# A change to a kernel

A Trainium2 kernel in Tile for eight cores. Each change is traced through the code before it is run; then its result is given, and at the end why.

## The inputs

From the reference program:

~~~python
D_MODEL = 1024
BATCH = 1
SEQ = 256
DEPTH = 2
DEC_BATCH = 1
DEC_SEQ = 256
PAST_LEN = 128
GRID_W = 64
HEAD_DIM = 64
A_HEADS = D_MODEL // 256
A_V_DIM = 2 * HEAD_DIM
A_WIDTH = A_HEADS * A_V_DIM
B_HEADS = D_MODEL // 128
B_WIDTH = B_HEADS * HEAD_DIM
AB_IN = 3 * A_WIDTH + 3 * B_WIDTH
C_HEADS = D_MODEL // HEAD_DIM
C_KV_HEADS = C_HEADS // 4
C_GROUP = C_HEADS // C_KV_HEADS
C_IN = (C_HEADS + 2 * C_KV_HEADS) * HEAD_DIM
ROPE_AXIS_DIM = HEAD_DIM // 2
ROPE_THETA = 10000.0
NA_ROWS_MAX = 8
NA_COLS = 16
Q_BLOCK = 128
D_FF = 2816
NORM_EPS = 1e-6
N_EVEN = (DEPTH + 1) // 2
N_ODD = DEPTH // 2
kernel_name = 'hybrid_diff_na_axial_gqa_macaron_encoder'
~~~

The reference program's inputs, by name, type and shape, before any split over the cores:

~~~text
x_prompt: bfloat16 [1, 256, 1024]
x_sample: bfloat16 [1, 256, 1024]
ffn1_norm: bfloat16 [2, 1024]
ffn1_w_gate: bfloat16 [2, 1024, 2816]
ffn1_w_up: bfloat16 [2, 1024, 2816]
ffn1_w_down: bfloat16 [2, 2816, 1024]
mix_norm: bfloat16 [2, 1024]
ab_w_in: bfloat16 [1, 1024, 3072]
ab_w_out: bfloat16 [1, 1024, 1024]
a_q_norm: bfloat16 [1, 64]
a_k_norm: bfloat16 [1, 64]
a_lambda_q1: bfloat16 [1, 64]
a_lambda_k1: bfloat16 [1, 64]
a_lambda_q2: bfloat16 [1, 64]
a_lambda_k2: bfloat16 [1, 64]
a_sub_norm: bfloat16 [1, 128]
b_q_norm: bfloat16 [1, 64]
b_k_norm: bfloat16 [1, 64]
b_rpb: bfloat16 [1, 8, 15, 31]
c_w_in: bfloat16 [1, 1024, 1536]
c_w_out: bfloat16 [1, 1024, 1024]
c_q_norm: bfloat16 [1, 64]
c_k_norm: bfloat16 [1, 64]
ffn2_norm: bfloat16 [2, 1024]
ffn2_w_gate: bfloat16 [2, 1024, 2816]
ffn2_w_up: bfloat16 [2, 1024, 2816]
ffn2_w_down: bfloat16 [2, 2816, 1024]
final_norm: bfloat16 [2, 1024]
~~~

## The kernel

This version passes the check below. Lines that stand in the diff are not repeated here, as marked.

~~~python
import math
from contextlib import ExitStack
import ml_dtypes
import numpy as np
import concourse.bass as bass
from concourse import mybir
BF = mybir.dt.bfloat16
H16 = mybir.dt.float16
F32 = mybir.dt.float32
F32R = mybir.dt.float32r
ALU = mybir.AluOpType
ACTF = mybir.ActivationFunctionType
AX = mybir.AxisListType
ENG = mybir.EngineType
GROUPS = [list(range(8))]
D, T, NK, TOK = 1024, 256, 8, 32
FF = 352
EPS = 1e-6
ALL = ("core_a", "core_b", "hbm")
KT = [(0, 128), (128, 128), (256, 96)]
def input_shard_spec():
    return {
        "ffn1_w_gate": (None, None, ALL),
        "ffn1_w_up": (None, None, ALL),
        "ffn1_w_down": (None, ALL, None),
        "ffn2_w_gate": (None, None, ALL),
        "ffn2_w_up": (None, None, ALL),
        "ffn2_w_down": (None, ALL, None),
        "b_rpb": (None, ALL, None, None),
        "c_w_out": (None, ALL, None),
    }
def _tables():
    ident = np.eye(128, dtype=np.float32)
    ones = np.full((128, 128), 1.0 / D, np.float32)
    blk = np.zeros((128, 128), np.float32)
    blk[:64, :64] = 1.0 / 64
    blk[64:, 64:] = 1.0 / 64
    ones128 = np.full((128, 128), 1.0 / 128, np.float32)
    rot = np.zeros((128, 128), np.float32)
    for m in range(128):
        if m % 32 < 16:
            rot[m + 16, m] = -1.0
        else:
            rot[m - 16, m] = 1.0
    c = np.arange(64)
    start = np.clip(c - 8, 0, 48)
# ... lines 47 to 53 stand in the diff
    inv = (10000.0 ** (-np.arange(0, 32, 2, dtype=np.float32) / 32)).astype(np.float32)
    pos = np.where((d // 32 == 0)[:, None], (t // 64)[None, :], (t % 64)[None, :]).astype(np.float32)
    ang = pos * inv[d % 16][:, None]
    cs = np.concatenate([np.cos(ang), np.sin(ang)], axis=1)
    alibi = np.zeros((8, 128, T), np.float32)
    for r in range(8):
        slope = 2.0 ** (-8.0 * (r // 2 + 1) / 4)
# ... lines 61 to 77 stand in the diff
        wp = es.enter_context(tc.sbuf_pool(name="wp", bufs=1))
        sb = es.enter_context(tc.sbuf_pool(name="sb", bufs=1))
        ps = es.enter_context(tc.psum_pool(name="ps", bufs=1))
        dr = es.enter_context(tc.tile_pool(name="dr", bufs=1, space=bass.MemoryType.DRAM))
        def psum(shape, tag, dt=F32):
            return ps.tile(shape, dt, name=tag, tag=tag, bufs={"gu": 3, "dn": 4, "ms": 1}[tag])
        nc.scalar.preload_act_table_set("natural_log_exp_and_others")
        xnames = ("x_prompt", "x_sample")
# ... lines 86 to 111 stand in the diff
            return t[:, 0 : NK * 2 * FF].rearrange("p (k c) -> p k c", k=NK), t[:, NK * 2 * FF : NW].rearrange("p (k c) -> p k c", k=3)
        def load_ffn(t, f, l, parts=1):
            g, d = ffn_views(t)
            step = NK // parts
            for a in range(parts):
                sl = slice(a * step, (a + 1) * step)
                for j, nm in enumerate(("gate", "up")):
                    src = ins[f"ffn{f}_w_{nm}"][l, :, :].rearrange("(k p) c -> p k c", p=128)
                    nc.sync.dma_start(out=g[:, sl, j * FF : (j + 1) * FF], in_=src[:, sl, :])
            src = ins[f"ffn{f}_w_down"][l, :, :]
            nc.sync.dma_start(out=d[:, 0:2, :], in_=src[0:256, :].rearrange("(k p) c -> p k c", p=128))
            nc.sync.dma_start(out=d[0:96, 2, :], in_=src[256:352, :])
            wgu[f, l], wdn[f, l] = g, d
        stg = wp.tile([128, NW], BF, name="stg", tag="stg")
        big = wp.tile([128, NW], F32R, name="big", tag="big")
        load_ffn(stg, 1, 0, parts=4)
        sg_, sd_ = ffn_views(stg)
# ... lines 129 to 134 stand in the diff
        pid64 = pid_sp * 64
        wab = wp.tile([128, NK, 576], BF, name="wab")
        abw = ins["ab_w_in"][0, :, :].rearrange("(k p) c -> p k c", p=128)
        alibi = wp.tile([128, T], BF, name="alibi_sb")
# ... lines 139 to 145 stand in the diff
            nc.sync.dma_start(out=wabo[64:128, 1, :], in_=ins["ab_w_out"][0, bass.ds(pid64 + 512, 64), :])
        late = {}
        def load_late():
            t = wp.tile([128, 2 * NW], BF, name="late", tag="big")
            o = NW
            wc = t[:, o : o + NK * 320].rearrange("p (k c) -> p k c", k=NK)
            o += NK * 320
            cw = ins["c_w_in"][0, :, :].rearrange("(k p) c -> p k c", p=128)
            hk = (pid_sp // 2) * 64
            for dst, off, n in ((0, pid_sp * 128, 128), (128, hk + 1024, 64), (192, hk + 1024, 64), (256, hk + 1280, 64)):
                nc.sync.dma_start(out=wc[:, :, dst : dst + n], in_=cw[:, :, bass.ds(off, n)])
            late["wc"] = wc
# ... lines 158 to 174 stand in the diff
            nc.vector.tensor_scalar(gq[:, 2:3], gains[:, 68:69], 0.125, None, ALU.mult)
            nc.vector.tensor_scalar(gq[:, 3:4], gains[:, 70:71], 0.8, None, ALU.mult)
        def gcol(kind, l):
            return {"ffn1": 0, "mix": 16, "ffn2": 32, "final": 48}[kind] + l * 8
        def gain(kind, l):
            c0 = gcol(kind, l)
            return gains[:, c0 : c0 + 8].unsqueeze(2).to_broadcast([128, 8, TOK])
        neglam = wp.tile([128, 1], F32, name="neglam")
        bbias = wp.tile([128, 2, 256], BF, name="bbias")
        def load_params():
            lamr = wp.tile([128, 4, 64], BF, name="lamr")
            for i, nm in enumerate(("a_lambda_q1", "a_lambda_k1", "a_lambda_q2", "a_lambda_k2")):
                nc.sync.dma_start(out=lamr[:, i, :], in_=ins[nm][:, :].to_broadcast([128, 64]))
            rp = wp.tile([7, 128], BF, name="rp")
            nc.gpsimd.memset(rp[:], 0.0)
            nc.sync.dma_start(out=rp[:, 49:80], in_=ins["b_rpb"][0, 0, 4:11, :])
            rpd = dr.tile([7, 64 * 128], BF, name="rpd")
            nc.sync.dma_start(out=rpd[:, :].rearrange("r (c n) -> r c n", c=64), in_=rp[:, :].unsqueeze(1).to_broadcast([7, 64, 128]))
            braw = wp.tile([128, 2, 4, 64], BF, name="braw")
            base = rpd[:, :]
            for i in range(2):
                for q2 in range(2):
                    src = bass.AP(tensor=base.tensor, offset=base.offset + (3 - 2 * i - q2) * 8192 + 64, ap=[[127, 64], [8192, 4], [1, 64]])
                    nc.sync.dma_start(out=braw[q2 * 64 : (q2 + 1) * 64, i, :, :], in_=src)
            return lamr, braw
        def make_params(lamr, braw):
            lamp = wp.tile([128, 2, 64], F32, name="lamp")
            lams = wp.tile([128, 2], F32, name="lams")
            for i in range(2):
                nc.vector.tensor_tensor(lamp[:, i, :], lamr[:, 2 * i, :], lamr[:, 2 * i + 1, :], ALU.mult)
            nc.vector.tensor_reduce(lams[:], lamp[:], AX.X, ALU.add)
            lame = wp.tile([128, 2], F32, name="lame")
            nc.scalar.activation(lame[:], lams[:], ACTF.Exp)
            nc.vector.scalar_tensor_tensor(neglam[:], lame[:, 1:2], -0.2, lame[:, 0:1], ALU.add, ALU.subtract)
            btmp = wp.tile([128, 8, 64], BF, name="btmp")
            nc.vector.tensor_tensor(btmp[:], braw[:].rearrange("p i r c -> p (i r) c"), m01.unsqueeze(1).to_broadcast([128, 8, 64]), ALU.mult)
            nc.vector.tensor_tensor(bbias[:].rearrange("p i (r c) -> p (i r) c", c=64), btmp[:], mneg.unsqueeze(1).to_broadcast([128, 8, 64]), ALU.add)
        def zeros(shape, nm, dt=H16):
            z = wp.tile(shape, dt, name=nm)
            nc.gpsimd.memset(z[:], 0.0)
            return z
        xs = [None, None]
        def make_x(s):
            xp = psum([128, NK, TOK], "ms", BF)
            for k in range(NK):
                nc.tensor.transpose(xp[:, k, :], x_own[s][:, k * 128 : (k + 1) * 128], ident[0:TOK, 0:TOK])
            x = sb.tile([128, NK, TOK], F32, name=f"x{s}", bufs=2)
            nc.vector.tensor_copy(x[:], xp[:])
            xs[s] = x
        def rsqrt(out, p):
            nc.scalar.activation(out, p, ACTF.Ln, bias=epst[:])
            nc.scalar.activation(out, out, ACTF.Exp, scale=-0.5)
        def first_h(s):
            ssq = sb.tile([128, 2], F32, name=f"ssq{s}")
            junk = sb.tile([128, 2, D], BF, name="junk", tag="hV")
            for i in range(2):
                nc.scalar.activation(junk[:, i, :], x_tok[s][:, i, :], ACTF.Square, accum_out=ssq[:, i : i + 1])
            r = sb.tile([128, 2], F32, name=f"r1{s}")
            nc.scalar.activation(r[:], ssq[:], ACTF.Ln, bias=epst[:], scale=1.0 / D)
            nc.scalar.activation(r[:], r[:], ACTF.Exp, scale=-0.5)
            dg = sb.tile([128, 2, 2, 128], H16, name=f"dg{s}")
# ... lines 236 to 241 stand in the diff
                p = psum([128, 2, T], "dn")
                n = 0
                for kk in range(2):
                    k = 2 * b + kk
                    for i in range(2):
                        for hl in range(2):
                            nc.tensor.matmul(p[:, kk, i * 128 : (i + 1) * 128], x_tok[s][:, i, k * 128 : (k + 1) * 128], dg[:, i, hl, :], start=n == 0, stop=n == 7, skip_group_check=True)
                            n += 1
                if b % 2 == 0:
                    nc.vector.tensor_tensor(hT[:, 2 * b : 2 * b + 2, :], p[:], gains[:, g0 + 2 * b : g0 + 2 * b + 2].unsqueeze(2).to_broadcast([128, 2, T]), ALU.mult)
                else:
                    for kk in range(2):
                        k = 2 * b + kk
                        nc.scalar.activation(hT[:, k, :], p[:, kk, :], ACTF.Copy, scale=gains[:, g0 + k : g0 + k + 1])
            return hT
        def rstd(x, s):
            sq = sb.tile([128, NK, TOK], F32R, name=f"sq{s}")
            nc.scalar.activation(sq[:], x[:], ACTF.Square)
            p = psum([128, TOK], "ms")
            for k in range(NK):
                nc.tensor.matmul(p[:], ones, sq[:, k, :], start=k == 0, stop=k == NK - 1)
            r = sb.tile([128, TOK], F32, name=f"r{s}")
            rsqrt(r[:], p[:])
            return r
        def bc(r):
            return r[:].unsqueeze(1).to_broadcast([128, NK, TOK])
        def norm(x, kind, l, s, dt=H16):
            xg = sb.tile([128, NK, TOK], F32, name=f"xg{s}")
            r = rstd(x, s)
            nc.vector.tensor_tensor(xg[:], x[:], gain(kind, l), ALU.mult)
            h = sb.tile([128, NK, TOK], dt, name=f"h{s}{dt}", bufs=2 if dt == F32 else 1)
            nc.vector.tensor_tensor(h[:], xg[:], bc(r), ALU.mult)
            return h
        def norm_hl(x, kind, l, s):
            h32 = norm(x, kind, l, s, F32)
            h = sb.tile([128, 2, NK, TOK], H16, name=f"hhl{s}")
            nc.scalar.copy(h[:, 0], h32[:])
            nc.vector.tensor_tensor(h[:, 1], h32[:], h[:, 0], ALU.subtract)
            return h
        def allgather(h, s, hl=False):
            n = NK * (2 if hl else 1)
            hT = sb.tile([128, 8, n, TOK], H16, name=f"hT{s}_{n}", tag=f"hT{s}")
            src = h[:].rearrange("p a k t -> p (a k) t") if hl else h[:]
            with tc.collective(replica_groups=GROUPS, shared_outs=[hT[:]], sems=1, stream=f"ag{s}") as cc:
                inc = cc.remote_dma_broadcast_einops(hT[:], src, remote_sem=cc.sems[0], repeat="R p k t -> S p R k t")
                cc.wait_inc(cc.sems[0], inc, acquire=[hT[:]])
            return hT
        def reduce_scatter(part, s):
            d = sb.tile([128, NK * TOK], part.dtype, name=f"d{s}{part.dtype}")
            with tc.collective(replica_groups=GROUPS, shared_outs=[d[:]], shared_ins=[part[:]], sems=1, stream=f"rs{s}") as cc:
                inc = cc.remote_dma_broadcast_einops(d[:], part[:], remote_sem=cc.sems[0], reduce="R p S f -> S p f", op=ALU.add)
                cc.wait_inc(cc.sems[0], inc, acquire=[d[:]], acquire_for_writing=[part[:]])
            return d
        def residual(s, d, coef):
            x = sb.tile([128, NK, TOK], F32, name=f"x{s}", bufs=2)
            nc.vector.scalar_tensor_tensor(x[:].rearrange("p k t -> p (k t)"), d[:], coef, xs[s][:].rearrange("p k t -> p (k t)"), ALU.mult, ALU.add)
            xs[s] = x
        def evacuate(part, pt, j):
            o = part[:].rearrange("p s (k t) -> p k s t", t=TOK)[:, 2 * j : 2 * j + 2, :, :]
            i = pt[:].rearrange("p k (s t) -> p k s t", t=TOK)
            for k in range(2):
                if j % 2 == 0:
# ... lines 304 to 310 stand in the diff
            for ki, (w, mv) in enumerate(kparts):
                for m in range(NK):
# ... lines 313 to 363 stand in the diff
            for a in range(2):
                dst = hV[:, 4 * a : 4 * a + 4, :].rearrange("p k (r t) -> p k r t", t=TOK)
                src = hT[:].rearrange("p r k t -> p k r t")[:, 4 * a : 4 * a + 4]
                nc.vector.tensor_copy(dst, src)
            return hV
        def softmax_prob(sp, n, nm):
            tg = {"A": "0", "B": "1", "C": nm[-1]}[nm[0]] + nm[1]
            mx = sb.tile([128, n], F32, name=f"mx{nm}", tag=f"mx{tg}")
            nc.vector.tensor_reduce(mx[:], sp, AX.X, ALU.max, negate=True)
            P = sb.tile([128, n, T], H16, name=f"P{nm}", tag=f"P{tg}")
            den = sb.tile([128, n], F32, name=f"den{nm}", tag=f"den{tg}")
            for i in range(n):
                nc.scalar.activation(P[:, i, :], sp[:, i, :], ACTF.Exp, bias=mx[:, i : i + 1], accum_out=den[:, i : i + 1])
            rd = sb.tile([128, n], F32, name=f"rd{nm}", tag=f"rd{tg}")
            nc.vector.reciprocal(rd[:], den[:])
            return P, rd
        def head_rstd(p, n, nm):
            w = n * T
            flat = p[:].rearrange("p a t -> p (a t)")
            tg = nm[0].replace("c", "a")
            sq = sb.tile([128, w], F32R, name=f"hsq{nm}", tag="hsq" + tg)
            nc.scalar.activation(sq[:], flat, ACTF.Square)
            ss = psum([128, w], "dn")
            nc.tensor.matmul(ss[:], blk, sq[:], start=True, stop=True)
            r = sb.tile([128, n, T], F32, name=f"hr{nm}", tag="hr" + tg)
            rsqrt(r[:].rearrange("p a t -> p (a t)"), ss[:])
            return r
        def mix_ab(s, hT, out):
            pa = psum([128, 2, T], "gu")
            for j in range(2):
                for k in range(2 * NK):
# ... lines 395 to 406 stand in the diff
            dyn = bass.ds(par_dv * 128, 128)
            for c in range(2):
                cs_ = slice(c * 64, c * 64 + 64)
                nc.vector.scalar_tensor_tensor(qzA[cs_, c, :], pa[cs_, 0, dyn], gq[cs_, 0:1], ra[cs_, 0, dyn], ALU.mult, ALU.mult)
            kA = sb.tile([128, T], F32, name="kA")
            nc.vector.scalar_tensor_tensor(kA[:], pa[:, 1, :], gains[:, 65:66], ra[:, 1, :], ALU.mult, ALU.mult)
            kB = sb.tile([128, T], F32, name="kB")
            nc.vector.scalar_tensor_tensor(kB[:], pb[:, 0, :], gains[:, 67:68], rb[:, 0, :], ALU.mult, ALU.mult)
            nc.vector.scalar_tensor_tensor(qzB[64:128, :], pb[0:64, 0, :], gq[0:64, 1:2], rb[0:64, 0, :], ALU.mult, ALU.mult)
            v = sb.tile([128, 2, 192], H16, name=f"v{s}")
            nc.scalar.copy(v[:], pv[:])
            sA = psum([128, 2, T], "dn")
            for c in range(2):
                nc.tensor.matmul(sA[:, c, :], qzA[:, c, :], kA[:], start=c == 0, stop=False, skip_group_check=True)
            for c in range(2):
                nc.tensor.matmul(sA[:, c, :], ident, alibi[:], start=False, stop=True, skip_group_check=True)
            sB = psum([128, 2, T], "dn")
            for i in range(2):
                nc.tensor.matmul(sB[:, i, :], qzB[:, i * 128 : (i + 1) * 128], kB[:], start=i == 0, stop=False, skip_group_check=True)
            for i in range(2):
                nc.tensor.matmul(sB[:, i, :], ident, bbias[:, i, :], start=False, stop=True, skip_group_check=True)
            PA, rdA = softmax_prob(sA, 2, f"A{s}")
            c1 = sb.tile([128, 1], F32, name=f"c1{s}")
            nc.vector.tensor_tensor(c1[:], rdA[:, 1:2], neglam[:], ALU.mult)
            t1 = sb.tile([128, T], F32, name="t1")
            nc.vector.tensor_scalar(t1[:], PA[:, 1, :], c1[:], None, ALU.mult)
            at = sb.tile([128, T], H16, name=f"at{s}")
            nc.vector.scalar_tensor_tensor(at[:], PA[:, 0, :], rdA[:, 0:1], t1[:], ALU.mult, ALU.add)
            PB, rdB = softmax_prob(sB, 2, f"B{s}")
            for i in range(2):
                nc.vector.tensor_scalar(PB[:, i, :], PB[:, i, :], rdB[:, i : i + 1], None, ALU.mult)
# ... lines 438 to 446 stand in the diff
            oA = psum([128, 128], "dn")
            for kt in range(2):
                nc.tensor.matmul(oA[:], v[:, kt, 0:128], pT[:, kt, 0:128], start=kt == 0, stop=kt == 1)
            oB = psum([128, T], "dn")
            for kt in range(2):
                nc.tensor.matmul(oB[:], v[:, kt, 64:192], pT[:, kt, 128:384], start=kt == 0, stop=kt == 1)
            sq = sb.tile([128, 128], F32R, name="osq")
            nc.scalar.activation(sq[:], oA[:], ACTF.Square)
            nc.scalar.copy(bT[s][64:128, :], oB[64:128, :])
            so = psum([128, 128], "ms")
            nc.tensor.matmul(so[:], ones128, sq[:], start=True, stop=True)
# ... lines 458 to 464 stand in the diff
            for j in range(2):
                for k in range(NK):
                    nc.tensor.matmul(pq[:, j, :], wc[:, k, j * 128 : (j + 1) * 128], hT[:, :, k, :], start=k == 0, stop=k == NK - 1)
            hV = token_major(s, hT)
            pv = psum([128, 2, 64], "gu")
            for i in range(2):
                for k in range(NK):
                    nc.tensor.matmul(pv[:, i, :], hV[:, k, i * 128 : (i + 1) * 128], wc[:, k, 256:320], start=k == 0, stop=k == NK - 1)
            yield
            r = head_rstd(pq, 2, f"c{s}")
            qg = sb.tile([128, 2, T], H16, name="qg")
            nc.scalar.activation(qg[:, 0, :], pq[:, 0, :], ACTF.Copy, scale=gq[:, 2:3])
            nc.scalar.activation(qg[:, 1, :], pq[:, 1, :], ACTF.Copy, scale=gains[:, 69:70])
            pr = psum([128, 2, T], "dn")
            nc.tensor.matmul(pr[:].rearrange("p a t -> p (a t)"), rot, qg[:].rearrange("p a t -> p (a t)"), start=True, stop=True)
            u1 = sb.tile([128, 2, T], F32, name="u1")
            nc.vector.tensor_tensor(u1[:], qg[:], cs[:, 0, :].unsqueeze(1).to_broadcast([128, 2, T]), ALU.mult)
            u2 = sb.tile([128, 2, T], F32, name="u2")
            nc.vector.tensor_tensor(u2[:], pr[:], cs[:, 1, :].unsqueeze(1).to_broadcast([128, 2, T]), ALU.mult)
            nc.vector.tensor_tensor(u1[:], u1[:], u2[:], ALU.add)
            kC = sb.tile([128, T], H16, name="kC")
            nc.vector.tensor_tensor(kC[:], u1[:, 1, :], r[:, 1, :], ALU.mult)
            for hd in range(2):
                hs = slice(hd * 64, hd * 64 + 64)
                nc.vector.tensor_tensor(qzC[s][hs, hd, :], u1[hs, 0, :], r[hs, 0, :], ALU.mult)
                nc.scalar.copy(vz[s][:, :, hd, hs], pv[:])
            Ps = []
            for hd in range(2):
                S = psum([128, 2, T], "dn")
                for i in range(2):
                    nc.tensor.matmul(S[:, i, :], qzC[s][:, hd, i * 128 : (i + 1) * 128], kC[:], start=True, stop=True)
                P, rd = softmax_prob(S, 2, f"C{s}{hd}")
                for i in range(2):
                    nc.vector.tensor_scalar(P[:, i, :], P[:, i, :], rd[:, i : i + 1], None, ALU.mult)
                Ps.append(P)
            yield
            tps = []
            for hd in range(2):
# ... lines 503 to 509 stand in the diff
                tps.append(pT)
            oT = sb.tile([128, T], H16, name=f"oT{s}")
            o = psum([128, T], "dn")
# ... lines 513 to 519 stand in the diff
            yp = psum([TOK, NK, 128], "gu", BF)
            for k in range(NK):
                nc.tensor.transpose(yp[:, k, :], y[:, k, :], ident)
            ys = sb.tile([TOK, D], BF, name=f"ys{s}")
            nc.vector.tensor_copy(ys[:, 0:512], yp[:].rearrange("t k d -> t (k d)")[:, 0:512])
            nc.scalar.copy(ys[:, 512:1024], yp[:].rearrange("t k d -> t (k d)")[:, 512:1024])
            yo = wp.tile([TOK, 8, D], BF, name=f"yo{s}", tag=("stg", "w11")[s])
            with tc.collective(replica_groups=GROUPS, shared_outs=[yo[:]], sems=1, stream=f"ag{s}") as cc:
                inc = cc.remote_dma_broadcast_einops(yo[:], ys[:], remote_sem=cc.sems[0], repeat="R t d -> S t R d")
                cc.wait_inc(cc.sems[0], inc, acquire=[yo[:]])
# ... lines 530 to 536 stand in the diff
                if stage == "mix":
                    yield from (mix_ab if l == 0 else mix_c)(s, hT, out)
                else:
                    yield from ffn(s, hT, int(stage[3]), l, out)
                part, coef = out[0]
                d = reduce_scatter(part, s)
                hook(s, n)
                yield
                if n == 5:
                    finish(s, d, coef)
                    return
                residual(s, d, coef)
                nxt, nl = STAGES[n + 1]
                if (stage, l) == ("ffn2", 0):
                    xs[s] = norm(xs[s], "final", 0, s, F32)
                if (nxt, nl) == ("mix", 0):
                    hT = allgather(norm_hl(xs[s], nxt, nl, s), s, hl=True)
                else:
                    hT = allgather(norm(xs[s], nxt, nl, s), s)
                yield
        def hook(s, n):
            if (s, n) == (0, 0):
                make_params(*praw)
            if (s, n) == (1, 0):
                load_late()
        aT = [zeros([128, T], f"aT{s}") for s in range(2)]
        bT = [zeros([128, T], f"bT{s}") for s in range(2)]
        qzA = zeros([128, 2, 128], "qzA", F32)
# ... lines 565 to 597 stand in the diff
~~~

## The check

Each version is built for the chip and then run in the instruction-level simulator with its race detector on. The run must end, and the outputs must be finite and agree with the reference within bounds. A version can fail by a data race, a semaphore race, a deadlock, NaN or inf, wrong values, a read of memory that it has not written, or a refusal by the build. The simulator fills memory that was never written with NaN and refuses most reads of bytes that still belong to an earlier tile. Tile gives a tile its slot at its first write; tiles of one tag take their slots in the order in which the code first writes them, while other ready work may be reordered; a deadlock over slots is found when the kernel is built.

## Change 1, to the kernel above

~~~diff
--- before.py
+++ after.py
@@ -47,7 +47,7 @@
     win = (c[None, :] >= start[:, None]) & (c[None, :] < start[:, None] + 16)
     m01 = np.tile(win.astype(np.float32), (2, 1))
     mneg = np.where(m01 > 0, 0.0, -1e30).astype(np.float32)
-    mats = np.concatenate([ident, ones, blk, ones128, rot, m01, mneg], axis=1)
+    mats = np.concatenate([ones, blk, ones128, rot, m01, mneg], axis=1)
     t = np.arange(T)
     p = np.arange(128)
     d = p % 64
@@ -61,17 +61,15 @@
         q = (r % 2) * 128 + np.arange(128)
         alibi[r] = -slope * np.abs(q[:, None] - t[None, :])
     bf = ml_dtypes.bfloat16
-    return mats.astype(bf), ident.astype(np.float16), cs.astype(np.float32), alibi.astype(bf)
+    ids = np.concatenate([ident.astype(bf).view(np.uint16), ident.astype(np.float16).view(np.uint16)], axis=1).view(bf)
+    late = np.concatenate([mats, cs], axis=1).astype(np.float32)
+    return ids, late, alibi.astype(bf)
 def kernel(tc, ins, outs):
     nc = tc.nc
-    mats_np, id16_np, cs_np, alibi_np = _tables()
-    mats_d = nc.inline_tensor(mats_np, name="mats")
-    id16_d = nc.inline_tensor(id16_np, name="id16")
-    cs_d = nc.inline_tensor(cs_np, name="cs")
+    ids_np, late_np, alibi_np = _tables()
+    ids_d = nc.inline_tensor(ids_np, name="ids")
+    late_d = nc.inline_tensor(late_np, name="latec")
     alibi_d = nc.inline_tensor(alibi_np, name="alibi")
-    pid_sp = nc.sync.partition_id()
-    pid_dv = nc.vector.partition_id()
-    par_dv = pid_dv % 2
     es = ExitStack()
     with es:
         es.enter_context(tc.manual_schedule(engines={ENG.PE, ENG.Activation, ENG.DVE, ENG.SP}))
@@ -86,26 +84,13 @@
         x_tok = [sb.tile([128, 2, D], BF, name=f"xtok{s}", tag=f"part{s}") for s in range(2)]
         x_own = [sb.tile([TOK, D], BF, name=f"xown{s}", tag=f"u{s + 1}") for s in range(2)]
         def load_x(s):
-            for i in range(2):
-                nc.sync.dma_start(out=x_tok[s][:, i, :], in_=ins[xnames[s]][0, i * 128 : (i + 1) * 128, :])
-        mats = wp.tile([128, 768], BF, name="mats_sb")
-        nc.scalar.dma_start(out=mats[:], in_=mats_d[:, :])
-        id16 = wp.tile([128, 128], H16, name="id16_sb")
-        nc.scalar.dma_start(out=id16[:], in_=id16_d[:, :])
-        ident, ones_b, blk_b, ones128_b, rot = (mats[:, i * 128 : (i + 1) * 128] for i in range(5))
-        m01, mneg = mats[:, 640:704], mats[:, 704:768]
-        matr = wp.tile([128, 384], F32R, name="matr")
-        nc.gpsimd.tensor_copy(matr[:], mats[:, 128:512])
-        ones, blk, ones128 = (matr[:, i * 128 : (i + 1) * 128] for i in range(3))
+            nc.sync.dma_start(out=x_tok[s][:], in_=ins[xnames[s]][0, :, :].rearrange("(i p) d -> p i d", p=128))
         load_x(0)
-        grow = wp.tile([96, 128], BF, name="grow")
-        nc.vector.memset(grow[:], 0.0)
-        for i, nm in enumerate(("ffn1_norm", "mix_norm", "ffn2_norm", "final_norm")):
-            nc.scalar.dma_start(out=grow[i * 16 : (i + 1) * 16, :], in_=ins[nm][:, :].rearrange("l (k p) -> (l k) p", p=128))
-        for i, nm in enumerate(("a_q_norm", "a_k_norm", "b_q_norm", "b_k_norm", "c_q_norm", "c_k_norm")):
-            for j in range(2):
-                nc.scalar.dma_start(out=grow[64 + i : 65 + i, j * 64 : (j + 1) * 64], in_=ins[nm][:, :])
-        nc.scalar.dma_start(out=grow[70:71, :], in_=ins["a_sub_norm"][:, :])
+        ids = wp.tile([128, 256], BF, name="ids_sb")
+        nc.scalar.dma_start(out=ids[:], in_=ids_d[:, :])
+        ident, id16 = ids[:, 0:128], ids[:, 128:256].bitcast(H16)
+        grow1 = wp.tile([16, 128], BF, name="grow1")
+        nc.scalar.dma_start(out=grow1[:], in_=ins["ffn1_norm"][:, :].rearrange("l (k p) -> (l k) p", p=128))
         wgu, wdn = {}, {}
         NW = NK * 2 * FF + 3 * D
         def ffn_views(t):
@@ -129,6 +114,18 @@
         bg_, bd_ = ffn_views(big)
         wgu[1, 0], wdn[1, 0] = bg_, bd_
         load_x(1)
+        latec = wp.tile([128, 640 + 512], F32, name="latec_sb")
+        nc.sync.dma_start(out=latec[:], in_=late_d[:, :])
+        cs = latec[:, 640:].rearrange("p (a t) -> p a t", a=2)
+        matb = wp.tile([128, 256], BF, name="matb")
+        nc.gpsimd.tensor_copy(matb[:], latec[:, 384:640])
+        rot, m01, mneg = matb[:, 0:128], matb[:, 128:192], matb[:, 192:256]
+        matr = wp.tile([128, 384], F32R, name="matr")
+        nc.gpsimd.tensor_copy(matr[:], latec[:, 0:384])
+        ones, blk, ones128 = (matr[:, i * 128 : (i + 1) * 128] for i in range(3))
+        pid_sp = nc.sync.partition_id()
+        pid_dv = nc.vector.partition_id()
+        par_dv = pid_dv % 2
         for s in range(2):
             nc.sync.dma_start(out=x_own[s][:], in_=ins[xnames[s]][0, bass.ds(pid_sp * TOK, TOK), :])
         head_sp = (pid_sp // 2) * 128
@@ -139,7 +136,7 @@
         wabo = wp.tile([128, 2, D], BF, name="wabo")
         nc.gpsimd.memset(wabo[0:64, 1, :], 0.0)
         def load_ab():
-            for dst, off, n in ((0, head_sp, 128), (128, head_sp + 512, 128), (256, pid64 + 1536, 64), (320, pid64 + 2048, 64), (384, head_sp + 1024, 128), (512, pid64 + 2560, 64)):
+            for dst, off, n in ((0, head_sp, 128), (128, head_sp + 512, 128), (448, pid64 + 1536, 64), (512, pid64 + 2048, 64), (256, head_sp + 1024, 128), (384, pid64 + 2560, 64)):
                 nc.sync.dma_start(out=wab[:, :, dst : dst + n], in_=abw[:, :, bass.ds(off, n)])
             nc.sync.dma_start(out=alibi[:], in_=alibi_d[bass.ds(pid_sp, 1), :, :].rearrange("o p t -> (o p) t"))
             nc.sync.dma_start(out=wabo[:, 0, :], in_=ins["ab_w_out"][0, bass.ds(head_sp, 128), :])
@@ -158,17 +155,24 @@
             late["wco"] = t[:, o : o + D]
             nc.sync.dma_start(out=late["wco"], in_=ins["c_w_out"][0, :, :])
             load_ffn(t[:, 0:NW], 2, 1)
-        cs = wp.tile([128, 2, T], F32, name="cs_sb")
+        grow2 = wp.tile([80, 128], BF, name="grow2")
+        nc.gpsimd.memset(grow2[:], 0.0)
+        def load_gains():
+            for i, nm in enumerate(("mix_norm", "ffn2_norm", "final_norm")):
+                nc.sync.dma_start(out=grow2[i * 16 : (i + 1) * 16, :], in_=ins[nm][:, :].rearrange("l (k p) -> (l k) p", p=128))
+            for i, nm in enumerate(("a_q_norm", "a_k_norm", "b_q_norm", "b_k_norm", "c_q_norm", "c_k_norm")):
+                nc.sync.dma_start(out=grow2[48 + i : 49 + i, :].rearrange("a (j c) -> a j c", j=2), in_=ins[nm][:, :].unsqueeze(1).to_broadcast([1, 2, 64]))
+            nc.sync.dma_start(out=grow2[54:55, :], in_=ins["a_sub_norm"][:, :])
         epst = wp.tile([128, 1], F32, name="epst")
         nc.vector.memset(epst[:], EPS)
         onet = wp.tile([128, 1], F32, name="onet")
         nc.vector.memset(onet[:], 1.0)
         gains = wp.tile([128, 96], F32, name="gains")
         gq = wp.tile([128, 4], F32, name="gq")
-        def make_gains():
-            gains_ps = psum([128, 96], "ms", BF)
-            nc.tensor.transpose(gains_ps[:], grow[:], ident[0:96, 0:96])
-            nc.vector.tensor_copy(gains[:], gains_ps[:])
+        def make_gains(g, c0, n):
+            gp = psum([128, n], "ms", BF)
+            nc.tensor.transpose(gp[:], g[:], ident[0:n, 0:n])
+            nc.vector.tensor_copy(gains[:, c0 : c0 + n], gp[:])
         def make_gq():
             nc.vector.tensor_scalar(gq[:, 0:1], gains[:, 64:65], 0.125, None, ALU.mult)
             nc.vector.tensor_scalar(gq[:, 1:2], gains[:, 66:67], 0.125, None, ALU.mult)
@@ -236,6 +240,7 @@
             for i in range(2):
                 nc.vector.tensor_scalar(dg[:, i, 0, :], ident, r[:, i : i + 1], None, ALU.mult)
                 nc.vector.scalar_tensor_tensor(dg[:, i, 1, :], ident, r[:, i : i + 1], dg[:, i, 0, :], ALU.mult, ALU.subtract)
+            yield
             hT = sb.tile([128, NK, T], F32R, name=f"hT{s}r", tag=f"hT{s}")
             g0 = gcol("ffn1", 0)
             for b in range(4):
@@ -304,7 +309,7 @@
                     nc.vector.tensor_copy(o[:, k], i[:, k])
                 else:
                     nc.scalar.copy(o[:, k], i[:, k])
-        def down(s, kparts, dt=H16):
+        def down(s, kparts, dt=H16, split=False):
             part = sb.tile([128, 8, NK * TOK], dt, name=f"part{s}{dt}", tag=f"part{s}")
             pts = [psum([128, 2, T], "dn") for _ in range(4)]
             n = len(kparts)
@@ -313,51 +318,57 @@
                     nc.tensor.matmul(pts[m // 2][:, m % 2, :], w[:, m * 128 : (m + 1) * 128], mv, start=ki == 0 and m % 2 == 0, stop=ki == n - 1, skip_group_check=True)
                     if ki == n - 1 and m % 2 == 1:
                         evacuate(part, pts[m // 2], m // 2)
+                if ki == 0 and split:
+                    yield
             return part
-        def swish(s, p, i, w, first):
-            th = sb.tile([128, T], F32, name=f"th{s}", bufs=2)
-            nc.scalar.activation(th[0:w, :], p[0:w, 0, :], ACTF.Exp, scale=-1.0)
-            nc.vector.tensor_scalar(th[0:w, :], th[0:w, :], 1e18, None, ALU.min)
-            nc.scalar.activation(th[0:w, :], th[0:w, :], ACTF.Ln, bias=onet[0:w, :])
-            nc.scalar.activation(th[0:w, :], th[0:w, :], ACTF.Exp, scale=-1.0)
-            sg = sb.tile([128, T], F32, name=f"sg{s}", bufs=2)
-            nc.vector.tensor_tensor(sg[0:w, :], th[0:w, :], p[0:w, 0, :], ALU.mult)
-            dt = F32R if first else H16
-            gt = sb.tile([128, T], dt, name=f"gt{s}_{i}{dt}", tag=f"gt{s}_{i}")
-            if first:
-                nc.vector.tensor_tensor(gt[0:w, :], sg[0:w, :], p[0:w, 1, :], ALU.mult)
-            else:
-                nc.vector.scalar_tensor_tensor(gt[0:w, :], sg[0:w, :], 0.0625, p[0:w, 1, :], ALU.mult, ALU.mult)
-            return gt
+        def swish(s, tiles, first):
+            ths, sgs, gts = {}, {}, {}
+            for i, p in tiles:
+                w = KT[i][1]
+                ths[i] = sb.tile([128, T], F32, name=f"th{s}_{i}", tag=f"th{s}_{i}")
+                nc.scalar.activation(ths[i][0:w, :], p[0:w, 0, :], ACTF.Exp, scale=-1.0)
+            for i, p in tiles:
+                w = KT[i][1]
+                nc.vector.tensor_scalar(ths[i][0:w, :], ths[i][0:w, :], 1e18, None, ALU.min)
+            for i, p in tiles:
+                w = KT[i][1]
+                nc.scalar.activation(ths[i][0:w, :], ths[i][0:w, :], ACTF.Ln, bias=onet[0:w, :])
+                nc.scalar.activation(ths[i][0:w, :], ths[i][0:w, :], ACTF.Exp, scale=-1.0)
+            for i, p in tiles:
+                w = KT[i][1]
+                sg = ths[i]
+                nc.vector.tensor_tensor(sg[0:w, :], ths[i][0:w, :], p[0:w, 0, :], ALU.mult)
+                dt = F32R if first else H16
+                gt = sb.tile([128, T], dt, name=f"gt{s}_{i}{dt}", tag=f"gt{s}_{i}")
+                if first:
+                    nc.vector.tensor_tensor(gt[0:w, :], sg[0:w, :], p[0:w, 1, :], ALU.mult)
+                else:
+                    nc.vector.scalar_tensor_tensor(gt[0:w, :], sg[0:w, :], 0.0625, p[0:w, 1, :], ALU.mult, ALU.mult)
+                gts[i] = gt
+            return gts
         def ffn(s, hT, f, l, out):
             g, dn = wgu[f, l], wdn[f, l]
             first = (f, l) == (1, 0)
-            kparts = []
+            gts = {}
             def mv(k):
                 return hT[:, k, :] if first else hT[:, :, k, :]
-            def tail(i, p):
-                w = KT[i][1]
-                gt = swish(s, p, i, w, first)
-                kparts.append((dn[0:w, i, :], gt[0:w, :]))
             if first and s == 0:
                 pts = [psum([128, 2, T], "gu") for _ in range(3)]
                 for k in range(NK):
                     for i, (c0, w) in enumerate(KT):
                         for j in range(2):
                             nc.tensor.matmul(pts[i][0:w, j, :], g[:, k, j * FF + c0 : j * FF + c0 + w], mv(k), start=k == 0 and j == 0, stop=k == NK - 1, skip_group_check=True)
-                for i in range(3):
-                    tail(i, pts[i])
                 yield
+                gts.update(swish(s, list(enumerate(pts)), first))
             else:
                 for i, (c0, w) in enumerate(KT):
                     p = psum([128, 2, T], "gu")
                     for j in range(2):
                         for k in range(NK):
                             nc.tensor.matmul(p[0:w, j, :], g[:, k, j * FF + c0 : j * FF + c0 + w], mv(k), start=k == 0, stop=k == NK - 1)
-                    if i == 2:
-                        yield
-                    tail(i, p)
-            part = down(s, kparts, F32 if first else H16)
+                    gts.update(swish(s, [(i, p)], first))
+            kparts = [(dn[0:w, i, :], gts[i][0:w, :]) for i, (c0, w) in enumerate(KT)]
+            part = yield from down(s, kparts, F32 if first else H16, split=not (first and s == 0))
             out.append((part, 0.5 if first else 8.0))
         def token_major(s, hT):
             hV = sb.tile([128, NK, T], H16, name=f"hV{s}", tag="hV")
@@ -395,12 +406,12 @@
                     nc.tensor.matmul(pa[:, j, :], wab[:, k % NK, j * 128 : (j + 1) * 128], hT[:, :, k, :], start=k == 0, stop=k == 2 * NK - 1)
             pb = psum([128, 1, T], "gu")
             for k in range(2 * NK):
-                nc.tensor.matmul(pb[:, 0, :], wab[:, k % NK, 256:384], hT[:, :, k, :], start=k == 0, stop=k == 2 * NK - 1)
+                nc.tensor.matmul(pb[:, 0, :], wab[:, k % NK, 448:576], hT[:, :, k, :], start=k == 0, stop=k == 2 * NK - 1)
             hV = token_major(s, hT)
             pv = psum([128, 2, 192], "gu")
             for i in range(2):
                 for k in range(NK):
-                    nc.tensor.matmul(pv[:, i, :], hV[:, k, i * 128 : (i + 1) * 128], wab[:, k, 384:576], start=k == 0, stop=k == NK - 1)
+                    nc.tensor.matmul(pv[:, i, :], hV[:, k, i * 128 : (i + 1) * 128], wab[:, k, 256:448], start=k == 0, stop=k == NK - 1)
             yield
             ra = head_rstd(pa, 2, f"a{s}")
             rb = head_rstd(pb, 1, f"b{s}")
@@ -438,9 +449,9 @@
             yield
             tp = psum([128, 2, 384], "dn", H16)
             for kt in range(2):
-                nc.tensor.transpose(tp[:, kt, 0:128], at[:, kt * 128 : (kt + 1) * 128], id16[:])
+                nc.tensor.transpose(tp[:, kt, 0:128], at[:, kt * 128 : (kt + 1) * 128], id16)
                 for i in range(2):
-                    nc.tensor.transpose(tp[:, kt, 128 + i * 128 : 256 + i * 128], PB[:, i, kt * 128 : (kt + 1) * 128], id16[:])
+                    nc.tensor.transpose(tp[:, kt, 128 + i * 128 : 256 + i * 128], PB[:, i, kt * 128 : (kt + 1) * 128], id16)
             pT = sb.tile([128, 2, 384], H16, name=f"pT{s}", tag=f"pTc{s}0")
             nc.vector.tensor_copy(pT[:, 0, :], tp[:, 0, :])
             nc.scalar.copy(pT[:, 1, :], tp[:, 1, :])
@@ -458,7 +469,7 @@
             ro = sb.tile([128, 128], F32, name="ro")
             rsqrt(ro[:], so[:])
             nc.vector.scalar_tensor_tensor(aT[s][:, dyn], oA[:], gq[:, 3:4], ro[:], ALU.mult, ALU.mult)
-            out.append((down(s, [(wabo[:, 1, :], bT[s][:]), (wabo[:, 0, :], aT[s][:])]), 1.0))
+            out.append(((yield from down(s, [(wabo[:, 1, :], bT[s][:]), (wabo[:, 0, :], aT[s][:])])), 1.0))
         def mix_c(s, hT, out):
             wc, wco = late["wc"], late["wco"]
             pq = psum([128, 2, T], "gu")
@@ -503,7 +514,7 @@
                 tp = psum([128, 2, T], "dn", H16)
                 for kt in range(2):
                     for i in range(2):
-                        nc.tensor.transpose(tp[:, kt, i * 128 : (i + 1) * 128], Ps[hd][:, i, kt * 128 : (kt + 1) * 128], id16[:])
+                        nc.tensor.transpose(tp[:, kt, i * 128 : (i + 1) * 128], Ps[hd][:, i, kt * 128 : (kt + 1) * 128], id16)
                 pT = sb.tile([128, 2, T], H16, name=f"pTc{s}{hd}", tag=f"pTc{s}{hd}")
                 nc.vector.tensor_copy(pT[:, 0, :], tp[:, 0, :])
                 nc.scalar.copy(pT[:, 1, :], tp[:, 1, :])
@@ -513,7 +524,7 @@
             for n, (hd, kt) in enumerate(((0, 0), (0, 1), (1, 0), (1, 1))):
                 nc.tensor.matmul(o[:], vz[s][:, kt, hd, :], tps[hd][:, kt, :], start=n == 0, stop=n == 3)
             nc.scalar.copy(oT[:], o[:])
-            out.append((down(s, [(wco, oT[:])]), 1.0))
+            out.append(((yield from down(s, [(wco, oT[:])])), 1.0))
         def finish(s, d, coef):
             residual(s, d, coef)
             y = norm(xs[s], "final", 1, s, BF)
@@ -530,7 +541,7 @@
             nc.sync.dma_start(out=outs[s][0, :, :].rearrange("(r t) d -> t r d", t=TOK), in_=yo[:])
         STAGES = [("ffn1", 0), ("mix", 0), ("ffn2", 0), ("ffn1", 1), ("mix", 1), ("ffn2", 1)]
         def stream(s):
-            hT = first_h(s)
+            hT = yield from first_h(s)
             yield
             for n, (stage, l) in enumerate(STAGES):
                 out = []
@@ -565,33 +576,39 @@
         qzB = zeros([128, T], "qzB", F32)
         qzC = [zeros([128, 2, T], f"qzC{s}") for s in range(2)]
         vz = [zeros([128, 2, 2, 128], f"vz{s}") for s in range(2)]
-        praw = load_params()
-        load_ab()
-        nc.sync.dma_start(out=cs[:], in_=cs_d[:, :].rearrange("p (a t) -> p a t", a=2))
-        make_gains()
-        streams = [stream(0), stream(1)]
-        next(streams[0])
-        for a in range(4):
+        def conv(a):
             sl = slice(2 * a, 2 * a + 2)
             nc.vector.tensor_copy(bg_[:, sl, 0:FF], sg_[:, sl, 0:FF])
             nc.scalar.copy(bg_[:, sl, FF : 2 * FF], sg_[:, sl, FF : 2 * FF])
+        load_gains()
+        praw = load_params()
+        load_ab()
+        make_gains(grow1, 0, 16)
+        streams = [stream(0), stream(1)]
+        next(streams[0])
+        conv(0)
+        conv(1)
+        next(streams[0])
+        conv(2)
+        conv(3)
         nc.gpsimd.tensor_copy(bd_[:, 0:2, :], sd_[:, 0:2, :])
         nc.gpsimd.tensor_copy(bd_[0:96, 2, :], sd_[0:96, 2, :])
+        next(streams[1])
+        next(streams[0])
+        next(streams[1])
+        make_gains(grow2, 16, 80)
         make_gq()
+        for s in range(2):
+            make_x(s)
         stg2 = wp.tile([128, NW], BF, name="stg2", tag="stg")
         load_ffn(stg2, 2, 0)
         w11 = wp.tile([128, NW], BF, name="w11", tag="w11")
         load_ffn(w11, 1, 1)
         live = [True, True]
-        n = 0
         while any(live):
             for s in range(2):
-                if live[s] and not (n == 0 and s == 1 and False):
+                if live[s]:
                     try:
                         next(streams[s])
                     except StopIteration:
                         live[s] = False
-            if n == 0:
-                for s in range(2):
-                    make_x(s)
-            n += 1
~~~

### Trace

1. Hunks in order.
- Tables: `mats` loses `ident`; new `ids` (two 16-bit identities) and `late` (float32 matrices plus `cs`).
- Loads: `load_x` becomes one DMA; `ids_sb` and `grow1` are new; `partition_id` calls move down.
- New `latec_sb`, `matb`; `matr` moves down and copies from `latec`.
- `wab` columns are permuted in `load_ab` and in the `pb`, `pv` matmuls.
- `grow2`, `load_gains`, `make_gains(g, c0, n)`.
- `first_h` gains a yield; `down` becomes a generator with `split`.
- `swish` takes lists and has tags `th{s}_{i}`; `ffn` loses its yield before the last tail.
- `id16[:]` becomes `id16`; three callers of `down` use `yield from`.
- The setup order changes: `conv`, early `next` calls, `make_x` before the loop.

2. Constants. `[ones, blk, ones128, rot, m01, mneg]` is 4*128 + 2*64 = 640 columns; `cs` adds 512, giving 1152, the width of `latec`. `latec[:, 384:640]` is rot, m01, mneg, and `matb` is sliced 0:128, 128:192, 192:256 accordingly. `matr` copies 0:384, cast from F32 to F32R; 1/1024, 1/64 and 1/128 are powers of two, hence exact. `-1e30` is rounded to bf16 on the copy instead of on the host. The Pool copies are SBUF to SBUF, which that engine reaches. `cs` has the [128, 2, 256] layout that `cs[:, 0, :]` expects.

3. `ids`: is the fp16 half intact? Both halves are viewed as uint16 and the result as bf16, so the DMA moves bits without a cast. `ids[:, 128:256].bitcast(H16)` keeps the 2-byte element size, at byte 256. It is already an access pattern, so the dropped `[:]` in the transposes matches.

4. Gains. `grow1` is 16 rows, all loaded, going to columns 0:16. `grow2`: rows 0:16, 16:32, 32:48 hold mix, ffn2 and final; 48 to 53 the head norms; 54 the sub norm; 55 to 79 stay zero from the memset. With `c0 = 16` these become columns 16, 32, 48, 64 to 69 and 70, exactly what `gcol`, `gq` and `gains[:, 65:66]` index. Each head-norm row takes [1, 2, 64], 128 elements.
Is any late column read before `make_gains(grow2, 16, 80)`? The earlier `next` calls reach only `first_h`, with `g0 = 0` and columns 0 to 7, and the ffn1 matmuls. `make_gq` follows it. Closed.

5. `wab`. Writes: qA 0:128, kA 128:256, vA 256:384, vB 384:448, qB 448:512, kB 512:576; together 576 columns with no gap. `pb` reads 448:576, so qB is in partitions 0:64 and kB in 64:128, as `qzB[64:128, :]` from `pb[0:64]` needs. `pv` reads 256:448: vA in 0:128, vB in 128:192, and `v[:, kt, 64:192]` puts vB in output rows 64:128, read by `oB[64:128, :]`. The values stand.

6. Moved ids and queue order. `pid_sp` is first used by the `x_own` DMA, after its new place; `par_dv` only in `mix_ab`. SP issues `latec` before `load_gains`; Pool's copies wait on `latec`, and `load_gains` waits on Pool's `grow2` memset. No earlier SP instruction needs that memset, so there is no circle.

7. Setup order. `next(streams[0])` stops after `dg`; `conv(0)`, `conv(1)`; the second `next` writes hT0 through four "dn" tiles; `conv(2)`, `conv(3)` finish `bg_`; Pool converts `bd_`. Only the third `next` runs the gate/up matmuls, which read all eight k slices of `bg_`. `stg2` reuses tag `stg` after these reads in code order. `big` is replaced in `hook(1, 0)`, after stream 1's `down` has been issued in full. `make_x` reads `x_own` (tags `u1`, `u2`) long before `mix_c` writes `u1`. `x_tok[1]` (tag `part1`) is read in the second `next(streams[1])`, before any `part1` write. Nothing reads early.

8. PSUM "gu" across the early yield. Stream 0 holds three "gu" tiles from its third `next` until `swish` in the loop's first trip. In between come `first_h(1)` on "dn", and `make_gains` and two `make_x` on "ms". No "gu" request falls in that gap.

9. The sharp question: `if ki == 0 and split: yield` leaves all four "dn" banks open with accumulation unfinished. If the other stream then writes a "dn" tile, that write waits for a release which depends on later PE instructions, a cycle in program order. Trips of the loop, s0 / s1:
- t1: s0 full `down` / s1 holds. t2: s0 residual, `norm_hl`, `allgather` / s1 finishes.
- t3 to t5: s0 `mix_ab` in three parts, its `down` unsplit; s1 runs `mix_ab` in t4 to t6.
- t7: s0 holds / s1 residual and `allgather`. t8: s0 finishes / s1 holds. t9: s0 residual and `norm` / s1 finishes.
- t10: s0 holds / s1 residual. t11: s0 finishes / s1 holds. t12: s0 residual / s1 finishes.
- t13 to t15: s0 `mix_c`; s1 in t14 to t16.
- t17: s0 holds / s1 residual. t18: s0 finishes / s1 holds. t19: s0 `finish` / s1 finishes.

In every gap the other stream uses `rstd` on "ms" and, in `finish`, `yp` on "gu". By then s1's "gu" tiles have been read by `swish`, which precedes `down`. No "dn" request lies in a gap.

10. Does the pause harm the accumulation itself? The Trainium skill's PSUM page says `first_mm` clears the written bits of its whole bank and quadrants. Each "dn" tile is [128, 2, 256] F32, 2048 bytes, one bank; `start` is set only for `ki == 0 and m % 2 == 0`. The matmuls issued in the gap go to other banks, so the bits of these four stay set until `ki` 1 and 2 add.

11. `swish`. `sg = ths[i]` writes in place, with one SBUF and one PSUM input, same index per element; Tile orders these through the tile. Widths are 128, 128, 96, and `dn[0:w, i, :]` meets `gts[i][0:w, :]`. In the next layer `th{s}_{i}` is rewritten after its last reader in code order. `gts` has all three keys before `kparts`.

12. Space per partition. Removed: mats 1536, id16 256, cs 2048, grow 256, th and sg 8192, sum 12288. Added: ids 512, grow1 256, latec 4608, matb 512, grow2 256, six th tiles 6144, sum 12288. Net growth is zero bytes.

13. Generators. `first_h` returns `hT` through `yield from`; every printed `down` call is delegated, and without `split` it never pauses. The ffn yield count is unchanged, one per call, so the collectives keep their relative order.

14. Weighing: no fault found. The riskiest access is the four "dn" banks held across the new yield, closed by the trip table: the other stream's segment is always residual plus gather, or `finish`, on "ms" and "gu". What is left is the builder's acceptance of the bitcast identity and the broadcast row load. The forecast is a pass.

Verdict before the run: it passes the check (chance of passing: 85 in 100).

### Result

The version passed the check.

## Why change 1 passed

A near version produced NaN or inf:

~~~text
concourse.bass_interp.WorkerFailure: Worker process crashed during simulation: 1 (exit code 1), 2 (exit code 1), 3 (exit code 1), 4 (exit code 1), 5 (exit code 1), 6 (exit code 1), 7 (exit code 1), 8 (exit code 1)
Worker 1 raised bass_rust.NonfiniteError: latec has 4960 nan elements, 2.3287259615384617%
(The other workers' errors are in this exception's `raised`, and on stderr.)
~~~

From that version to this one:

~~~diff
--- before.py
+++ after.py
@@ -63,5 +63,5 @@
     bf = ml_dtypes.bfloat16
     ids = np.concatenate([ident.astype(bf).view(np.uint16), ident.astype(np.float16).view(np.uint16)], axis=1).view(bf)
-    late = np.concatenate([mats.astype(bf).view(np.uint16), cs.astype(np.float32).view(np.uint16)], axis=1).view(bf)
+    late = np.concatenate([mats, cs], axis=1).astype(np.float32)
     return ids, late, alibi.astype(bf)
 def kernel(tc, ins, outs):
@@ -115,9 +115,10 @@
         wgu[1, 0], wdn[1, 0] = bg_, bd_
         load_x(1)
-        latec = wp.tile([128, 640 + 2 * 512], BF, name="latec_sb")
+        latec = wp.tile([128, 640 + 512], F32, name="latec_sb")
         nc.sync.dma_start(out=latec[:], in_=late_d[:, :])
-        ones_b, blk_b, ones128_b, rot = (latec[:, i * 128 : (i + 1) * 128] for i in range(4))
-        m01, mneg = latec[:, 512:576], latec[:, 576:640]
-        cs = latec[:, 640:].bitcast(F32).rearrange("p (a t) -> p a t", a=2)
+        cs = latec[:, 640:].rearrange("p (a t) -> p a t", a=2)
+        matb = wp.tile([128, 256], BF, name="matb")
+        nc.gpsimd.tensor_copy(matb[:], latec[:, 384:640])
+        rot, m01, mneg = matb[:, 0:128], matb[:, 128:192], matb[:, 192:256]
         matr = wp.tile([128, 384], F32R, name="matr")
         nc.gpsimd.tensor_copy(matr[:], latec[:, 0:384])
~~~

The easiest place to break was the merged constant tensor that carries `cs`. The line that keeps it right is `late = np.concatenate([mats, cs], axis=1).astype(np.float32)`, matched by the tile's `F32`.

The near version stored the float32 bits of `cs` as bf16 pairs, `cs.astype(np.float32).view(np.uint16)` then `.view(bf)`. It undid this only later, with `.bitcast(F32)`. Its tensor had 640 + 1024 = 1664 columns, and 4960 of 128 * 1664 = 212992 elements is 2.32873%, the message's figure. So the message counts the bf16 view. Cosines and sines are at most 1 in size and `mats` is finite, so the NaN patterns must be low halves of float32 words. The name `latec` fits the inline tensor (the tile is `latec_sb`), so the check likely fell on that source or its load.

The deciding rule fits the message: each operand is judged in the dtype of the view through which it is read, and the load reads `late_d[:, :]` as bf16, before any later bitcast. In float32 all 1152 columns are finite, and `matb` and `matr` are converted by value.

`ids` still puns fp16 as bf16, but its fp16 half holds only 0 and 0x3C00, both finite in bf16.

The near kernel on a chip: not run; a plain copy of bits there would have kept `cs`.

The trace in hindsight. The forecast was right. Step 9 decided it: its trip table shows no "dn" request while a split `down` holds all four banks, and steps 4, 5 and 7 settle gains, columns and early reads. Step 12 recounts to 12288 bytes on each side.



The gap is in steps 2 and 3. They check layout and casts, and step 3 accepts fp16 bits stored as bf16 without testing whether those patterns are finite as bf16, the very test the near version failed on `latec`. They are finite here: 0 and 0x3C00. The run settles step 14's two doubts, the bitcast identity and the broadcast row load, for the build and the simulator only.

To carry over. When constants of different dtypes are packed into one tensor by reinterpreting bits, test whether the packed bits are finite in the dtype of each view through which they are read, the load's view included: two zero-one identities are, while low halves of float32 cosines as bf16 need not be.
